# A change to a kernel

A Trainium2 kernel in Tile for eight cores. Each change is traced through the code before it is run; then its result is given, and at the end why.

## The inputs

From the reference program:

~~~python
D_MODEL = 1024
BATCH = 1
SEQ = 128
DEPTH = 1
DEC_BATCH = 1
DEC_SEQ = 1024
PAST_LEN = 128
GRID_W = 64
N_HEADS_A = 8
HEAD_K = 128
HEAD_V = 128
D_A = N_HEADS_A * HEAD_V
N_GROUPS_B = 4
GROUP_B = 128
D_B = N_GROUPS_B * GROUP_B
CHUNK = 32
EPS = 1e-6
SPLITS = (D_A, 2 * D_A, 3 * D_A, 4 * D_A, 5 * D_A, 5 * D_A + D_B, 5 * D_A + 2 * D_B,
          5 * D_A + 2 * D_B + D_MODEL)
D_IN = 5 * D_A + 2 * D_B + 2 * D_MODEL
kernel_name = "hgrn2_fnet_gated_diffusion_step"
_drawn_inputs = setup_float32
def setup_float32(seed: int = 0) -> dict:
    key = jax.random.key(0)
    ks = jax.random.split(key, 16)
    D = D_MODEL
    f32 = jnp.float32
    return {
        "x_prompt": jax.random.normal(ks[0], (BATCH, SEQ, D), f32),
        "x_sample": jax.random.normal(ks[1], (DEC_BATCH, DEC_SEQ, D), f32),
        "state_hgrn": 0.3 * jax.random.normal(ks[2], (DEC_BATCH, DEPTH, 2, N_HEADS_A, HEAD_K, HEAD_V), f32),
        "c": jax.random.normal(ks[3], (DEC_BATCH, D), f32),
        "c_ctx": jax.random.normal(ks[4], (D,), f32),
        "norm_w": 1.0 + 0.01 * jax.random.normal(ks[5], (DEPTH, D), f32),
        "w_ada": 0.5 * D ** -0.5 * jax.random.normal(ks[6], (DEPTH, D, 3 * D), f32),
        "b_ada": 0.02 * jax.random.normal(ks[7], (DEPTH, 3 * D), f32),
        "w_in": D ** -0.5 * jax.random.normal(ks[8], (DEPTH, D, D_IN), f32),
        "lb_raw": 0.5 * jax.random.normal(ks[9], (DEPTH, 2, D_A), f32),
        "gnorm_w": 1.0 + 0.01 * jax.random.normal(ks[10], (DEPTH, D_A), f32),
        "w_pa": D_A ** -0.5 * jax.random.normal(ks[11], (DEPTH, D_A, D), f32),
        "w_pb": D_B ** -0.5 * jax.random.normal(ks[12], (DEPTH, D_B, D), f32),
        "w_o": D ** -0.5 * jax.random.normal(ks[13], (DEPTH, D, D), f32),
        "final_norm_w": 1.0 + 0.01 * jax.random.normal(ks[14], (D,), f32),
    }
def setup_float32(seed=0):
    import zlib
    import numpy as np
    out = dict(_drawn_inputs(seed))
    spreads = {}
    factors = {'state_hgrn': 200.0, 'norm_w': 16.872, 'gnorm_w': 200.0, 'final_norm_w': 179.858}
    for name, (base, spread) in spreads.items():
        noise = np.random.default_rng([zlib.crc32(name.encode()), seed]).standard_normal(out[name].shape)
        drawn = base * np.exp(spread * noise) if base else spread * noise
        out[name] = __import__('jax').numpy.asarray(drawn.astype(out[name].dtype))
    for name, factor in factors.items():
        out[name] = (out[name] * factor).astype(out[name].dtype)
    return out
def setup_inputs():
    return {k: jnp.asarray(v).astype(jnp.bfloat16) for k, v in setup_float32(0).items()}
~~~

## The kernel

This version passes the check below. Parts that the changes do not touch are left out, as marked.

~~~python
import numpy as np
import ml_dtypes
import concourse.bass as bass
from concourse import mybir
from concourse.libnrt import PhysicalAddress
from concourse.replica_groups import get_dma_mask_from_physical, logical_to_physical_core_id
BF = mybir.dt.bfloat16
F32 = mybir.dt.float32
U8 = mybir.dt.uint8
AF = mybir.ActivationFunctionType
ALU = mybir.AluOpType
ALL = ("core_a", "core_b", "hbm")
EPS = 1e-6
T = 1152
NCH = 9
GROUPS = [list(range(8))]
# ... lines 17 to 23 left out
def _tables():
# ... lines 25 to 29 left out
        return np.concatenate([np.sin(a), np.cos(a)], axis=-1).astype(bf)
    def dft(n, scale):
        j = np.arange(n)
        a = 2 * np.pi * ((j[:, None] * j[None, :]) % n) / n
        return (np.cos(a) * scale), (np.sin(a) * scale)
    cl, sl = dft(1024, 1 / 32.0)
    cp, sp = dft(128, 1 / np.sqrt(128.0))
    cc, sc = dft(128, 1 / np.sqrt(128.0))
    chan = np.concatenate(
# ... lines 39 to 50 stand in the diff
    fl[:, 0:513] = cl[:, 0:513]
    fl[:, 520:1032] = sl[:, 0:512]
    return {
        "posr": emb(16),
        "posc": np.tile(emb(64), (2, 1)),
# ... lines 56 to 63 left out
def _arms(tc):
    for arm in tc.SwitchCoreId([mybir.EngineType.Pool], n=128):
        me = arm.logical % 8
        phys = [logical_to_physical_core_id(arm.logical - me + r, arm.node_id_4, trn_type="TRN2") for r in range(8)]
        yield me, [PhysicalAddress.from_phys(p) for p in phys], [get_dma_mask_from_physical(arm.pa.phys, p) for p in phys]
def split_engines(me, legal):
    free = 0xFFFF
    masks = {}
# ... lines 72 to 74 left out
        masks[r] = sum(got)
        free &= ~masks[r]
    return masks
def exchange(tc, cc, sem, pieces):
    for me, pa, legal in _arms(tc):
        masks = split_engines(me, legal)
        cc.remote_dma_fused(
            [
                bass.RemoteDMATransfer(
                    dma_engine_mask=masks[r],
                    pieces=[
                        ([bass.Src(src)], [bass.Dst(dst, rid=pa[r].rid, pnc=pa[r].pnc, write_sem=sem.sem)])
                        for src, dst in pieces(me, r)
                    ],
                )
                for r in range(8)
            ]
        )
def kernel(tc, ins, outs):
    nc = tc.nc
    pid = nc.partition_id()
    tab = {k: nc.inline_tensor(v, name="tab_" + k) for k, v in _tables().items()}
# ... lines 97 to 101 left out
    with ExitStack() as es:
        sb = es.enter_context(tc.sbuf_pool(name="sb", bufs=1))
        wk = es.enter_context(tc.sbuf_pool(name="wk", bufs=2))
        px_cm = tc.sbuf_pool(name="px", bufs=1)
        px = px_cm.__enter__()
        ps = es.enter_context(tc.psum_pool(name="ps", bufs=4))
        def bank(shape, dt=F32, tag="s"):
            return ps.tile(shape, dt, tag=tag, name="bank")
        onesm = sb.tile([128, 128], BF, name="onesm")
# ... lines 111 to 117 left out
        xt = sb.tile([128, 1024], BF, name="xt")
        rown = px.tile([128, 512], BF, name="rown")
        nc.sync.dma_start(out=xt[:], in_=xs_d[0].rearrange("(h r i) f -> h r i f", h=2, r=8)[:, bass.ds(pid, 1)])
        nc.sync.dma_start(
            out=rown[:],
            in_=tab["posr"][:, :].rearrange("(h r) f -> h r f", h=2)[:, bass.ds(pid, 1), :].broadcast_to([2, 64, 512]),
# ... lines 124 to 140 stand in the diff
            t = wbig[:, i, :].rearrange("p (k c) -> p k c", c=128)
            c0 = 0
            d = None
            for col, n in segs:
                d = nc.sync.dma_start(
                    out=t[:, :, c0 : c0 + n], in_=w_in[0, :, bass.ds(col, n)].rearrange("(k p) c -> p k c", p=128)
# ... lines 147 to 167 stand in the diff
            pt = bank([128, 8, 128], BF)
            for k in range(8):
                nc.tensor.transpose(pt[:, k, :], xn[:, k * 128 : k * 128 + 128], ident[:])
# ... lines 171 to 238 stand in the diff
        w_za, _ = wseg(5, (pid * 128 + 4096, 128))
        w_ga, _ = wseg(6, (pid * 128 + 6144, 128))
        w_gb, _ = wseg(7, (pid * 128 + 7168, 128))
        s0 = sb.tile([128, 2, 128], BF, name="s0")
        nc.sync.dma_start(out=s0[:], in_=ins["state_hgrn"][0, 0, :, 0].rearrange("d c v -> c d v"))
        chan = sb.tile([128, 128], BF, name="chan")
        nc.sync.dma_start(out=chan[:], in_=tab["chan"][bass.ds(pid % 2, 1), :, :].rearrange("a p c -> p (a c)"))
        px_cm.__exit__(None, None, None)
        pf_cm = tc.sbuf_pool(name="pf", bufs=1, reuse_waits="tile")
        pf = pf_cm.__enter__()
        fl = pf.tile([128, 8, 1040], BF, name="fl")
        cp = sb.tile([128, 256], BF, name="cp")
        gn_b = sb.tile([128, 1], BF, name="gn_b")
# ... lines 252 to 258 stand in the diff
                for k in range(8):
                    r = ht[:, k, t0 : t0 + n]
                    o = p[:, 0:n]
                    if perm:
                        r = r.rearrange("p (c j s) -> p c s j", j=4, s=32)
                        o = o.rearrange("p (c s j) -> p c s j", j=4, s=32)
                    nc.tensor.matmul(o, w[:, k, :], r, start=k == 0, stop=k == 7)
                evac(p[:, 0:n], t0, n)
        qs = sb.tile([128, T], BF, name="qs")
        f_f = sb.tile([128, T], F32, name="f_f")
        f_b = sb.tile([128, T], F32, name="f_b")
        g_f = sb.tile([128, T], BF, name="g_f")
        g_b = sb.tile([128, T], BF, name="g_b")
        ks_f = sb.tile([128, T], BF, name="ks_f")
        ks_b = sb.tile([128, T], BF, name="ks_b")
        qp_f = sb.tile([128, T], BF, name="qp_f")
        qp_b = sb.tile([128, T], BF, name="qp_b")
        ksum = sb.tile([128, T], BF, name="ksum")
        za = sb.tile([128, T], BF, name="za")
        zb = sb.tile([64, T], BF, name="zb")
        ut = sb.tile([128, T], BF, name="ut")
        vt = sb.tile([128, 9, 128], BF, name="vt")
        vtp = sb.tile([128, 9, 128], BF, name="vtp")
        ya_a = sb.tile([128, 8, 80], BF, name="ya_a")
        ya_b = sb.tile([128, 8, 64], BF, name="ya_b")
        yb = sb.tile([64, 8, 144], BF, name="yb")
        gates = sb.tile([128, 8, 2, 144], BF, name="gates")
        def by_token_owner(t, t0):
            return {0: t[:, :, 0:64], 512: t[:, :, 80:144], 1024: t[:, :, 64:80]}[t0]
        def as3(ap, t0):
            return ap.rearrange("p (s t) -> p s t", s=8)
        def silu_evac(dst):
            def f(p, t0, n):
                sg = wk.tile([128, 512], BF, name="sg")
                nc.scalar.activation(sg[:, 0:n], p, AF.Sigmoid)
                nc.vector.tensor_mul(dst[:, t0 : t0 + n], sg[:, 0:n], p)
            return f
        def forget_evac(f_, g_, k_):
            def f(p, t0, n):
                nc.scalar.activation(f_[:, t0 : t0 + n], p, AF.Sigmoid)
                nc.scalar.activation(k_[:, t0 : t0 + n], p, AF.Sigmoid, scale=-1.0)
                nc.vector.tensor_copy(g_[:, t0 : t0 + n], f_[:, t0 : t0 + n])
            return f
        def gate_evac(comp):
            def f(p, t0, n):
                nc.scalar.activation(by_token_owner(gates[:, :, comp, :], t0), as3(p, t0), AF.Sigmoid)
            return f
        def uz_evac(p, t0, n):
            nc.scalar.copy(ut[64:128, t0 : t0 + n], p[64:128])
# ... lines 308 to 317 stand in the diff
                    return bass.RemoteDMATransfer(
                        dma_engine_mask=mask,
                        srcs=[bass.Src(a) for a in src_dst[:1]],
                        dsts=[bass.Dst(src_dst[1] if src_dst else None, rid=pa[r].rid, pnc=pa[r].pnc, write_sem=cc.sems[0].sem)],
                    )
# ... lines 323 to 325 left out
            cc.wait_inc(cc.sems[0], 30, acquire=[ut[0:64]])
        nc.vector.tensor_copy(fl[0:1, 0, 0:1], ut[0:1, 0:1])
        nc.sync.dma_start(out=fl[:], in_=tab["fl"][:, :].rearrange("(k p) c -> p k c", p=128))
        nc.sync.dma_start(out=cp[:], in_=tab["cp"][:, :])
        xpown = pf.tile([16, 1024], BF, name="xpown")
        nc.sync.dma_start(out=xpown[:], in_=xp_d[0, bass.ds(pid * 16, 16), :])
        fnw = pf.tile([128, 1024], BF, name="fnw")
# ... lines 333 to 473 stand in the diff
            p = bank([128, 8, 128], BF)
            for n in range(8):
                nc.tensor.transpose(p[:, n, :], kk[:, n * 128 : n * 128 + 128], ident[:])
            nc.tensor.transpose(pk8[:, d, :], kk[:, 1024:1152], ident[:])
            cp_ = (nc.scalar.copy, nc.vector.tensor_copy)[d]
# ... lines 479 to 481 left out
        stf = [s0[:, 0, :], s0[:, 1, :]]
        newst = sb.tile([128, 2, 128], BF, name="newst")
        for g in range(4):
            p = bank([128, 2, 2, 128])
            for i in range(2):
                st = 2 * g + i
                for d in range(2):
                    n = 8 if st == 7 else st if d == 0 else 7 - st
                    nc.tensor.matmul(p[:, i, d, :], kt[d][:, n, :], vtp[:, n, :], start=True, stop=True)
            for i in range(2):
                st = 2 * g + i
                if st == 7:
                    nc.scalar.copy(newst[:], p[:, i])
# ... lines 495 to 509 stand in the diff
            if nn == 128:
                b = bank([128, 2, 128], tag=tag)
                p, pq = b[:, 0, :], b[:, 1, :]
            else:
                p, pq = bank([128, 512], tag=tag), bank([128, 512], tag=tag)
# ... lines 515 to 525 left out
            r1 = wk.tile([128, 512], F32, name="r1")
            nc.scalar.activation(r1[:, 0:nn], pq[:, 0:nn], AF.Ln, bias=epsc[:])
            nc.scalar.activation(r1[:, 0:nn], r1[:, 0:nn], AF.Exp, scale=-0.5)
            o1 = wk.tile([128, 512], BF, name="o1")
            nc.vector.scalar_tensor_tensor(o1[:, 0:nn], p[:, 0:nn], gn[:], r1[:, 0:nn], op0=ALU.mult, op1=ALU.mult)
# ... lines 531 to 565 stand in the diff
            nc.tensor.transpose(p[:, k, :], xt[:, k * 128 : k * 128 + 128], ident[:])
        nc.scalar.copy(xot[:, :, 0:64], p[:, :, 0:64])
        nc.scalar.copy(xot[:, :, 80:144], p[:, :, 64:128])
        p = bank([128, 8, 16], BF)
        for k in range(8):
            nc.tensor.transpose(p[:, k, :], xpown[:, k * 128 : k * 128 + 128], ident[0:16, 0:16])
        nc.scalar.copy(xot[:, :, 64:80], p[:])
        rcg = sb.tile([128, 8, 2, 144], BF, name="rcg")
        stall = sb.tile([128, 8, 2, 128], BF, name="stall")
        rca_a = sb.tile([128, 8, 80], BF, name="rca_a")
        rca_b = sb.tile([128, 8, 64], BF, name="rca_b")
        rcb = sb.tile([128, 4, 144], BF, name="rcb")
        with tc.collective(
# ... lines 579 to 589 stand in the diff
            cc.wait_inc(cc.sems[2], 16, acquire=[rca_a[:]])
            cc.wait_inc(cc.sems[3], 16, acquire=[rca_b[:]])
            cc.wait_inc(cc.sems[4], 16, acquire=[rcb[:]])
        gtb = f_f[:].rearrange("p (q c) -> p q c", c=144)
        for v, c0, n in ((0, 0, 64), (1, 64, 16), (0, 80, 64)):
# ... lines 595 to 597 left out
            nc.sync.dma_start(out=wo[:, k, :], in_=ins["w_o"][0, k * 128 : k * 128 + 128, :])
        mg = ks_f[:].rearrange("p (q c) -> p q c", c=144)
        m1 = ks_b[:].rearrange("p (q c) -> p q c", c=144)
        m2 = g_f[:].rearrange("p (q c) -> p q c", c=144)
        z = g_b[:].rearrange("p (q c) -> p q c", c=144)
# ... lines 603 to 608 stand in the diff
                for d in range(4):
                    w0 = (d0 + d) * 128
                    for k in range(8):
# ... lines 612 to 628 stand in the diff
                p = bank([128, 4, n])
                for d in range(4):
                    w0 = (d0 + d) * 128
                    for k in range(8):
                        nc.tensor.matmul(p[:, d, :], wo[:, k, w0 : w0 + 128], mg[:, k, c0 : c0 + n], start=k == 0, stop=k == 7)
                sl = (slice(None), slice(d0, d0 + 4), slice(c0, c0 + n))
                nc.vector.tensor_mul(z[sl], p[:], gtb[sl])
                nc.vector.tensor_add(z[sl], z[sl], xot[sl])
            p = bank([128, 1024], BF, tag="p")
            for k in range(8):
                nc.tensor.transpose(p[0:n, k * 128 : k * 128 + 128], z[:, k, c0 : c0 + n], ident[:])
            junk = wk.tile([128, 1024], BF, name="junk")
            s2 = wk.tile([128, 1], F32, name="s2")
            nc.scalar.activation(junk[0:n, :], p[0:n, :], AF.Square, accum_out=s2[0:n, :])
            zf = wk.tile([128, 1024], BF, name="xn")
            nc.vector.tensor_mul(zf[0:n, :], p[0:n, :], fnw[0:n, :])
            s3 = wk.tile([128, 1], F32, name="s3")
# ... lines 646 to 656 stand in the diff
        def to_rank0(cc, near, far, src, dst):
            for me, pa, legal in _arms(tc):
                if me:
                    cc.remote_dma_fused(
                        [
                            bass.RemoteDMATransfer(
                                dma_engine_mask=legal[0],
                                srcs=[bass.Src(src)],
                                dsts=[bass.Dst(dst[:, me], rid=pa[0].rid, pnc=pa[0].pnc, write_sem=(near if me < 4 else far).sem)],
# ... lines 666 to 668 left out
                else:
                    cc.wait_entry_barrier(synchronizes=[dst])
                    cc.wait_inc(near, sum(bin(legal[r]).count("1") for r in range(1, 4)), acquire=[dst[:, 1:4]])
                    cc.wait_inc(far, sum(bin(legal[r]).count("1") for r in range(4, 8)), acquire=[dst[:, 4:8]])
        with tc.collective(replica_groups=GROUPS, shared_outs=[ysall_a, ysall_b], sems=4) as cc:
            to_rank0(cc, cc.sems[0], cc.sems[1], ys_a[:], ysall_a)
            out_proj(80, 64, ys_b)
            to_rank0(cc, cc.sems[2], cc.sems[3], ys_b[:], ysall_b)
# ... lines 677 to 690 left out
~~~

## The check

Each version is built for the chip and then run in the instruction-level simulator with its race detector on. The run must end, and the outputs must be finite and agree with the reference within bounds. A version can fail by a data race, a semaphore race, a deadlock, NaN or inf, wrong values, a read of memory that it has not written, or a refusal by the build. The simulator fills memory that was never written with NaN and refuses most reads of bytes that still belong to an earlier tile. Tile gives a tile its slot at its first write; tiles of one tag take their slots in the order in which the code first writes them, while other ready work may be reordered; a deadlock over slots is found when the kernel is built.

## Change 1, to the kernel above

~~~diff
--- before.py
+++ after.py
@@ -39,12 +39,12 @@
         [cc.reshape(128, 2, 64), -sc.reshape(128, 2, 64)], axis=2
     ).transpose(1, 0, 2)
     s = np.arange(32)
-    masks = np.zeros((6, 32, 32), np.uint8)
+    masks = np.zeros((11, 32, 32), np.uint8)
     masks[0] = np.eye(32)
     for i, m in enumerate((1, 2, 4, 8, 16)):
         same = (s[:, None] // (2 * m)) == (s[None, :] // (2 * m))
-        diff = (s[:, None] // m) != (s[None, :] // m)
-        masks[i + 1] = same & diff
+        masks[2 * i + 1] = same & (s[:, None] // m < s[None, :] // m)
+        masks[2 * i + 2] = same & (s[:, None] // m > s[None, :] // m)
     masks = np.tile(masks.transpose(1, 0, 2), (4, 1, 1))
     chan = np.stack([np.concatenate([chan[e][64 * (1 - e) : 64 * (2 - e)], chan[e][64 * e : 64 * e + 64]]) for e in range(2)])
     fl = np.zeros((1024, 1040))
@@ -124,17 +124,17 @@
         )
         posc = sb.tile([128, 512], BF, name="posc")
         nc.scalar.dma_start(out=posc[:], in_=tab["posc"][:, :])
-        cvec = sb.tile([16, 128], BF, name="cvec")
-        nc.scalar.dma_start(out=cvec[0:8, :], in_=ins["c"][0, :].rearrange("(k p) -> k p", p=128))
-        nc.scalar.dma_start(out=cvec[8:16, :], in_=ins["c_ctx"][:].rearrange("(k p) -> k p", p=128))
         ident = sb.tile([128, 128], BF, name="ident")
-        nc.sync.dma_start(out=ident[:], in_=tab["ident"][:, :])
+        nc.scalar.dma_start(out=ident[:], in_=tab["ident"][:, :])
+        cvec = sb.tile([24, 128], BF, name="cvec")
+        for i, row in enumerate((ins["c"][0, :], ins["c_ctx"][:], ins["norm_w"][0, :])):
+            nc.scalar.dma_start(out=cvec[8 * i : 8 * i + 8, :], in_=row.rearrange("(k p) -> k p", p=128))
+        bada = sb.tile([1, 384], BF, name="bada")
+        nc.sync.dma_start(out=bada[:], in_=ins["b_ada"][:, :])
         wada = px.tile([128, 8, 384], BF, name="wada")
         wada_d = ins["w_ada"][0].rearrange("(k p) m -> p k m", p=128)
         nc.sync.dma_start(out=wada[:, 0:4], in_=wada_d[:, 0:4])
         nc.sync.dma_start(out=wada[:, 4:8], in_=wada_d[:, 4:8])
-        bada = sb.tile([1, 384], BF, name="bada")
-        nc.sync.dma_start(out=bada[:], in_=ins["b_ada"][:, :])
         xp = px.tile([128, 1024], BF, name="xp")
         wbig = sb.tile([128, 8, 1024], BF, name="wbig")
         def wseg(i, *segs):
@@ -147,21 +147,32 @@
                 )
                 c0 += n
             return t, d
-        w_ff, _ = wseg(0, (pid * 128 + 1024, 128))
+        w_q, _ = wseg(0, (pid * 128, 128))
         identf = sb.tile([16, 16], F32, name="identf")
         nc.sync.dma_start(out=identf[:], in_=tab["identf"][:, :])
-        nw_b = sb.tile([128, 8], BF, name="nw_b")
-        nc.sync.dma_start(out=nw_b[:], in_=ins["norm_w"][0, :].rearrange("(k p) -> p k", p=128))
         nc.sync.dma_start(out=xp[:], in_=xp_d[0])
         pw = bank([128, 128], tag="p")
-        for _ in range(44):
-            nc.tensor.matmul(pw[:], onesm[:], onesm[:], start=True, stop=True)
-        def normed(x, name):
+        def spin(n):
+            for _ in range(n):
+                nc.tensor.matmul(pw[:], onesm[:], onesm[:], start=True, stop=True)
+        spin(36)
+        pc = bank([128, 24], BF)
+        tc.keep_in_program_order(nc.tensor.transpose(pc[:], cvec[:], ident[0:24, 0:24]))
+        csig = sb.tile([128, 16], F32, name="csig")
+        nc.scalar.activation(csig[:], pc[:, 0:16], AF.Sigmoid)
+        csil = sb.tile([128, 8, 2], BF, name="csil")
+        nw_b = sb.tile([128, 8], F32, name="nw_b")
+        spin(14)
+        def normed(x, name, first=()):
             junk = wk.tile([128, 1024], BF, name="junk")
-            ss = sb.tile([128, 1], F32, name="ss_" + name)
-            nc.scalar.activation(junk[:], x[:], AF.Square, accum_out=ss[:])
+            ss = sb.tile([128, 2], F32, name="ss_" + name)
+            for h in (1, 0):
+                nc.scalar.activation(
+                    junk[:, h * 512 : h * 512 + 512], x[:, h * 512 : h * 512 + 512], AF.Square, accum_out=ss[:, h : h + 1]
+                )
             rstd = sb.tile([128, 1], F32, name="rstd_" + name)
-            nc.vector.tensor_scalar(rstd[:], ss[:], 1.0 / 1024, EPS, op0=ALU.mult, op1=ALU.add)
+            nc.vector.tensor_add(rstd[:], ss[:, 0:1], ss[:, 1:2])
+            nc.vector.tensor_scalar(rstd[:], rstd[:], 1.0 / 1024, EPS, op0=ALU.mult, op1=ALU.add)
             nc.gpsimd.tensor_tensor(rstd[:], rstd[:], nhalf[:, 0:1], op=ALU.pow)
             xn = wk.tile([128, 1024], BF, name="xn")
             nc.vector.tensor_scalar(xn[:], x[:], rstd[:], None, op0=ALU.mult)
@@ -171,68 +182,72 @@
             return pt
         nc.vector.tensor_add(xt[:, 512:1024], xt[:, 512:1024], posc[:])
         nc.vector.tensor_add(xt[:, 0:512], xt[:, 0:512], rown[:])
-        pt = normed(xt, "s")
-        xg = px.tile([128, 8, 128], BF, name="xg")
-        nc.vector.tensor_copy(xg[:, 0:4], pt[:, 0:4])
-        nc.scalar.copy(xg[:, 4:8], pt[:, 4:8])
-        xall = px.tile([128, 8, 8, 128], BF, name="xall")
-        pc = bank([128, 16], BF)
-        nc.tensor.transpose(pc[:], cvec[:], ident[0:16, 0:16])
-        csig = sb.tile([128, 16], F32, name="csig")
-        nc.scalar.activation(csig[:], pc[:], AF.Sigmoid)
-        csil = sb.tile([128, 8, 2], BF, name="csil")
         nc.vector.tensor_mul(
-            csil[:].rearrange("p k v -> p v k"), csig[:].rearrange("p (v k) -> p v k", v=2), pc[:].rearrange("p (v k) -> p v k", v=2)
+            csil[:].rearrange("p k v -> p v k"),
+            csig[:].rearrange("p (v k) -> p v k", v=2),
+            pc[:, 0:16].rearrange("p (v k) -> p v k", v=2),
         )
-        pm = bank([2, 384])
-        for k in range(8):
-            nc.tensor.matmul(pm[:], csil[:, k, :], wada[:, k, :], start=k == 0, stop=False)
+        nc.vector.tensor_copy(nw_b[:], pc[:, 16:24])
         ones1 = sb.tile([1, 2], BF, name="ones1")
         nc.vector.memset(ones1[:], 1.0)
-        nc.tensor.matmul(pm[:], ones1[:], bada[:], start=False, stop=True)
+        pm = bank([2, 384], tag="p")
+        nc.tensor.matmul(pm[:], ones1[:], bada[:], start=True, stop=False)
+        for k in range(4):
+            nc.tensor.matmul(pm[:], csil[:, k, :], wada[:, k, :], start=False, stop=False)
+        pt = normed(xt, "s")
+        xg = px.tile([128, 2, 8, 64], BF, name="xg")
+        nc.vector.tensor_copy(xg[:, 0], pt[:, :, 0:64])
+        nc.scalar.copy(xg[:, 1], pt[:, :, 64:128])
+        xall = px.tile([128, 2, 8, 8, 64], BF, name="xall")
+        for k in range(4, 8):
+            nc.tensor.matmul(pm[:], csil[:, k, :], wada[:, k, :], start=False, stop=k == 7)
         mrow = sb.tile([2, 384], F32, name="mrow")
         nc.scalar.copy(mrow[:], pm[:])
+        spin(36)
         mall = sb.tile([16, 384], F32, name="mall")
-        with tc.collective(replica_groups=GROUPS, shared_outs=[mall[:], xall[:]], sems=2) as cc:
-            i0 = cc.remote_dma_broadcast_einops(mall[:], mrow[:], remote_sem=cc.sems[0], repeat="R p c -> S (R p) c")
-            i1 = cc.remote_dma_broadcast_einops(xall[:], xg[:], remote_sem=cc.sems[1], repeat="R p k t -> S p R k t")
-            cc.wait_inc(cc.sems[0], i0, acquire=[mall[:]])
-            cc.wait_inc(cc.sems[1], i1, acquire=[xall[:]])
-        pmt = bank([128, 3, 16])
+        with tc.collective(replica_groups=GROUPS, shared_outs=[mall[:], xall[:]], sems=3) as cc:
+            i0 = cc.remote_dma_broadcast_einops(xall[:, 0], xg[:, 0], remote_sem=cc.sems[0], repeat="R p k t -> S p R k t")
+            i1 = cc.remote_dma_broadcast_einops(mall[:], mrow[:], remote_sem=cc.sems[1], repeat="R p c -> S (R p) c")
+            i2 = cc.remote_dma_broadcast_einops(xall[:, 1], xg[:, 1], remote_sem=cc.sems[2], repeat="R p k t -> S p R k t")
+            nc.gpsimd.tensor_copy(wbig[0:1, 1, 0:1], mrow[0:1, 0:1])
+            cc.wait_inc(cc.sems[0], i0, acquire=[xall[:, 0]])
+            cc.wait_inc(cc.sems[1], i1, acquire=[mall[:]])
+            cc.wait_inc(cc.sems[2], i2, acquire=[xall[:, 1]])
+        pmt = bank([128, 3, 16], tag="p")
         for j in range(3):
             nc.tensor.transpose(pmt[:, j, :], mall[:, j * 128 : j * 128 + 128], identf[:])
         modt = sb.tile([128, 2, 24], F32, name="modt")
+        amul = sb.tile([128, 2, 8], F32, name="amul")
         for v in range(2):
             nc.vector.tensor_copy(
                 modt[:, v, :].rearrange("p (r j) -> p j r", j=3), pmt[:].rearrange("p j (r v) -> p j r v", v=2)[:, :, :, v]
             )
-        amul = sb.tile([128, 2, 8], F32, name="amul")
-        for v in range(2):
             nc.vector.scalar_tensor_tensor(
                 amul[:, v, :], modt[:, v, 8:16], 1.0, nw_b[:], op0=ALU.add, op1=ALU.mult
             )
         ht = sb.tile([128, 8, T], BF, name="ht")
         pp = normed(xp, "p")
-        for k in range(8):
-            nc.vector.tensor_scalar(
-                ht[:, k, 1024:1152], pp[:, k, :], amul[:, 1, k : k + 1], modt[:, 1, k : k + 1], op0=ALU.mult, op1=ALU.add
-            )
-        for h in range(2):
+        def modulate(h):
             for k in range(8):
-                src = xall[:, :, k, h * 64 : h * 64 + 64]
+                src = xall[:, h, :, k, :]
                 dst = ht[:, k, h * 512 : h * 512 + 512].rearrange("p (r i) -> p r i", r=8)
                 sc, sh = amul[:, 0, k : k + 1], modt[:, 0, k : k + 1]
                 if k in (2, 5):
                     nc.scalar.activation(dst, src, AF.Identity, bias=sh, scale=sc)
                 else:
                     nc.vector.tensor_scalar(dst, src, sc, sh, op0=ALU.mult, op1=ALU.add)
-        nc.vector.tensor_copy(wbig[0:1, 1, 0:1], xall[0:1, 0, 0, 0:1])
-        w_fb, gate = wseg(1, (pid * 128 + 2048, 128))
+        modulate(0)
+        for k in range(8):
+            nc.vector.tensor_scalar(
+                ht[:, k, 1024:1152], pp[:, k, :], amul[:, 1, k : k + 1], modt[:, 1, k : k + 1], op0=ALU.mult, op1=ALU.add
+            )
+        modulate(1)
+        w_ff, gate = wseg(1, (pid * 128 + 1024, 128))
         es.enter_context(tc.issue_after(gate.ins))
-        w_q, _ = wseg(2, (pid * 128, 128))
+        w_fb, _ = wseg(2, (pid * 128 + 2048, 128))
         w_uz, _ = wseg(3, (pid * 64 + 5632, 64), (pid * 64 + 5120, 64))
         w_v, _ = wseg(4, (pid * 128 + 3072, 128))
-        masks = sb.tile([128, 6, 32], U8, name="masks")
+        masks = sb.tile([128, 11, 32], U8, name="masks")
         nc.sync.dma_start(out=masks[:], in_=tab["masks"][:, :, :])
         perm = sb.tile([128, 128], BF, name="perm")
         nc.sync.dma_start(out=perm[:], in_=tab["perm"][:, :])
@@ -252,7 +267,7 @@
         nc.sync.dma_start(out=gn_b[:], in_=ins["gnorm_w"][0, :].unsqueeze(1))
         wpb = sb.tile([128, 4, 1024], BF, name="wpb")
         wpa = sb.tile([128, 8, 1024], BF, name="wpa")
-        spans = ((0, 512), (512, 512), (1024, 128))
+        spans = ((0, 512), (1024, 128), (512, 512))
         def proj(w, evac, perm=False, only=None):
             for t0, n in spans if only is None else (spans[only],):
                 p = bank([128, 512], tag="p")
@@ -308,10 +323,122 @@
             sg = wk.tile([128, 512], BF, name="sg")
             nc.scalar.activation(sg[0:64, 0:n], p[0:64], AF.Sigmoid)
             nc.vector.tensor_mul(zb[:, t0 : t0 + n], sg[0:64, 0:n], p[0:64])
+        proj(w_q, silu_evac(qs), True)
         proj(w_ff, forget_evac(f_f, g_f, ks_f), True)
-        proj(w_fb, forget_evac(f_b, g_b, ks_b), True)
-        proj(w_q, silu_evac(qs), True)
-        proj(w_uz, uz_evac)
+        def proj_v(c0):
+            n = min(4, 9 - c0)
+            p = bank([128, 4, 128], tag="p")
+            for j in range(n):
+                for k in range(8):
+                    nc.tensor.matmul(
+                        p[:, j, :], ht[:, k, (c0 + j) * 128 : (c0 + j) * 128 + 128], w_v[:, k, :], start=k == 0, stop=k == 7
+                    )
+            nc.scalar.copy(vt[:, c0 : c0 + n, :], p[:, 0:n, :])
+            p = bank([128, 4, 128], tag="p")
+            nc.tensor.matmul(p[:, 0:n, :], perm[:], vt[:, c0 : c0 + n, :], start=True, stop=True)
+            nc.scalar.copy(vtp[:, c0 : c0 + n, :], p[:, 0:n, :])
+        attd = sb.tile([128, 9, 32], BF, name="attd")
+        attf = sb.tile([128, 9, 128], BF, name="attf")
+        nc.gpsimd.memset(attd[:], 0.0)
+        def blk(t, n, j):
+            return t[:, n * 128 : n * 128 + 128].rearrange("p (s j) -> p j s", j=4)[:, j, :]
+        def half(t, n, j):
+            return t[:, n * 128 : n * 128 + 128].rearrange("p (s j) -> p j s", j=4)[:, 2 * j : 2 * j + 2, :]
+        def chunk(t, n):
+            return t[:, n * 128 : n * 128 + 128].rearrange("p (s j) -> p j s", j=4)
+        def place(idx, p):
+            nc.vector.copy_predicated(attd[:], masks[:, idx, :].unsqueeze(1).broadcast_to([128, 9, 32]), p[:])
+        def views(m):
+            nbh = 16 // m if m <= 16 else 1
+            if m <= 16:
+                return (
+                    lambda t: t[:].rearrange("p (b h i j) -> p h b i j", h=2, i=m, j=4),
+                    lambda t: t[:].rearrange("p (b h j) -> p h b j", h=2, j=4),
+                    lambda a: a.unsqueeze(2).broadcast_to([128, 9 * nbh, m, 4]),
+                )
+            if m == 32:
+                return (
+                    lambda t: t[:].rearrange("p (n s c h) -> p h n s c", h=2, c=2, s=32),
+                    lambda t: t[:].rearrange("p (n c h) -> p h n c", h=2, c=2),
+                    lambda a: a.unsqueeze(2).broadcast_to([128, 9, 32, 2]),
+                )
+            return (
+                lambda t: t[:].rearrange("p (n s h i) -> p h n s i", h=2, i=2, s=32),
+                lambda t: t[:].rearrange("p (n h) -> p h n", h=2),
+                lambda a: a.unsqueeze(2).unsqueeze(3).broadcast_to([128, 9, 32, 2]),
+            )
+        fs, gs, kss, qps = (f_f, f_b), (g_f, g_b), (ks_f, ks_b), (qp_f, qp_b)
+        tob = [{}, {}]
+        tot = [None, None]
+        levels = (1, 2, 4, 8, 16, 32, 64)
+        def totals(d):
+            nc.vector.tensor_mul(qps[d][:], qs[:], gs[d][:])
+            cur = fs[d]
+            tob[d][1] = gs[d]
+            for m in levels:
+                nb = T // (2 * m)
+                _, tv, _ = views(m)
+                v = tv(cur)
+                nt = sb.tile([128, nb], F32, name=f"tot{d}_{m}")
+                nsh = nt[:] if m == 64 else nt[:].rearrange("p (b j) -> p b j", j=4 if m <= 16 else 2)
+                nc.gpsimd.tensor_mul(nsh, v[:, 0], v[:, 1])
+                cur = nt
+                if m < 64:
+                    tob[d][2 * m] = sb.tile([128, nb], BF, name=f"tob{d}_{m}")
+                    nc.scalar.copy(tob[d][2 * m][:], nt[:])
+            tot[d] = cur
+        def level(d, li):
+            m = levels[li]
+            kk, qq = kss[d], qps[d]
+            hq = 1 - d
+            if m <= 16:
+                p = bank([128, 9, 32])
+                for n in range(NCH):
+                    for j in range(4):
+                        nc.tensor.matmul(p[j * 32 : j * 32 + 32, n, :], blk(kk, n, j), blk(qq, n, j), start=True, stop=True)
+            elif m == 32:
+                p = bank([128, 9, 32])
+                for n in range(NCH):
+                    for j in (d, d + 2):
+                        nc.tensor.matmul(p[j * 32 : j * 32 + 32, n, :], blk(kk, n, j), blk(qq, n, j ^ 1), start=True, stop=True)
+                for j in (d, d + 2):
+                    eng = nc.scalar.copy if j < 2 else nc.vector.tensor_copy
+                    eng(attf[j * 32 : j * 32 + 32, :, (j ^ 1) * 32 : (j ^ 1) * 32 + 32], p[j * 32 : j * 32 + 32])
+            else:
+                for n0, nn in ((0, 8), (8, 1)):
+                    p = bank([128, 8, 64])
+                    for n in range(n0, n0 + nn):
+                        for j in (2 * d, 2 * d + 1):
+                            nc.tensor.matmul(
+                                p[j * 32 : j * 32 + 32, n - n0, :], blk(kk, n, j), half(qq, n, hq), start=True, stop=True
+                            )
+                    eng = nc.scalar.copy if d else nc.vector.tensor_copy
+                    eng(attf[d * 64 : d * 64 + 64, n0 : n0 + nn, hq * 64 : hq * 64 + 64], p[d * 64 : d * 64 + 64, 0:nn])
+            lr, tv, bc = views(m)
+            kv, qv, t = lr(kk), lr(qq), tv(tob[d][m])
+            nc.vector.tensor_mul(kv[:, 1 - hq], kv[:, 1 - hq], bc(t[:, hq]))
+            nc.vector.tensor_mul(qv[:, hq], qv[:, hq], bc(t[:, 1 - hq]))
+            if m <= 16:
+                place(2 * li + 1 + d, p)
+        nc.gpsimd.tensor_copy(ksum[:], ks_f[:])
+        totals(0)
+        za_ = lambda i: proj(w_za, silu_evac(za), only=i)
+        ga_ = lambda i: proj(w_ga, gate_evac(0), only=i)
+        gb_ = lambda i: proj(w_gb, gate_evac(1), only=i)
+        uz_ = lambda i: proj(w_uz, uz_evac, only=i)
+        fb_ = lambda i: proj(w_fb, forget_evac(f_b, g_b, ks_b), True, only=i)
+        fb_(0)
+        level(0, 0)
+        fb_(1)
+        fb_(2)
+        level(0, 1)
+        totals(1)
+        nc.vector.tensor_add(ksum[:], ksum[:], ks_b[:])
+        uz_(0)
+        level(0, 2)
+        level(1, 0)
+        uz_(1)
+        uz_(2)
         with tc.collective(replica_groups=GROUPS, shared_outs=[ut[0:64]], sems=1) as cc:
             for me, pa, legal in _arms(tc):
                 def to(r, mask, *src_dst):
@@ -333,141 +460,32 @@
         nc.sync.dma_start(out=fnw[:], in_=ins["final_norm_w"][:].unsqueeze(0).broadcast_to([128, 1024]))
         nc.sync.dma_start(out=wpa[:], in_=ins["w_pa"][0].rearrange("(k p) c -> p k c", p=128))
         nc.sync.dma_start(out=wpb[:], in_=ins["w_pb"][0].rearrange("(k p) c -> p k c", p=128))
-        def proj_v(c0):
-            n = min(4, 9 - c0)
-            p = bank([128, 4, 128], tag="p")
-            for j in range(n):
-                for k in range(8):
-                    nc.tensor.matmul(
-                        p[:, j, :], ht[:, k, (c0 + j) * 128 : (c0 + j) * 128 + 128], w_v[:, k, :], start=k == 0, stop=k == 7
-                    )
-            nc.scalar.copy(vt[:, c0 : c0 + n, :], p[:, 0:n, :])
-            p = bank([128, 4, 128], tag="p")
-            nc.tensor.matmul(p[:, 0:n, :], perm[:], vt[:, c0 : c0 + n, :], start=True, stop=True)
-            nc.scalar.copy(vtp[:, c0 : c0 + n, :], p[:, 0:n, :])
-        nc.vector.tensor_mul(qp_f[:], qs[:], g_f[:])
-        nc.vector.tensor_mul(qp_b[:], qs[:], g_b[:])
-        nc.vector.tensor_add(ksum[:], ks_f[:], ks_b[:])
-        attd = sb.tile([128, 9, 32], BF, name="attd")
-        attf = sb.tile([128, 9, 128], BF, name="attf")
-        nc.gpsimd.memset(attd[:], 0.0)
-        def blk(t, n, j):
-            return t[:, n * 128 : n * 128 + 128].rearrange("p (s j) -> p j s", j=4)[:, j, :]
-        def half(t, n, j):
-            return t[:, n * 128 : n * 128 + 128].rearrange("p (s j) -> p j s", j=4)[:, 2 * j : 2 * j + 2, :]
-        def chunk(t, n):
-            return t[:, n * 128 : n * 128 + 128].rearrange("p (s j) -> p j s", j=4)
-        def diag_level(idx, kk, qq):
-            p = bank([128, 9, 32])
-            for n in range(NCH):
-                for j in range(4):
-                    nc.tensor.matmul(p[j * 32 : j * 32 + 32, n, :], blk(kk, n, j), blk(qq, n, j), start=True, stop=True)
-            return lambda: nc.vector.copy_predicated(
-                attd[:], masks[:, idx, :].unsqueeze(1).broadcast_to([128, 9, 32]), p[:]
-            )
-        fill = [lambda i=i: proj(w_za, silu_evac(za), only=i) for i in range(3)]
-        fill += [lambda i=i: proj(w_ga, gate_evac(0), only=i) for i in range(2)]
-        fill += [lambda c0=c0: proj_v(c0) for c0 in (0, 4, 8)]
-        fill += [lambda: proj(w_ga, gate_evac(0), only=2)]
-        fill += [lambda i=i: proj(w_gb, gate_evac(1), only=i) for i in range(3)]
-        late = diag_level(0, ksum, qs)
-        tot_f, tot_b = f_f, f_b
-        tob_f, tob_b = g_f, g_b
-        for li, m in enumerate((1, 2, 4, 8, 16, 32, 64)):
-            nb = T // (2 * m)
-            if m <= 16:
-                nbh = 16 // m
-                def lr(t):
-                    v = t[:].rearrange("p (b h i j) -> p h b i j", h=2, i=m, j=4)
-                    return v[:, 0], v[:, 1]
-                def tv(t):
-                    v = t[:].rearrange("p (b h j) -> p h b j", h=2, j=4)
-                    return v[:, 0], v[:, 1]
-                def bc(a):
-                    return a.unsqueeze(2).broadcast_to([128, 9 * nbh, m, 4])
-            elif m == 32:
-                def lr(t):
-                    v = t[:].rearrange("p (n s c h) -> p h n s c", h=2, c=2, s=32)
-                    return v[:, 0], v[:, 1]
-                def tv(t):
-                    v = t[:].rearrange("p (n c h) -> p h n c", h=2, c=2)
-                    return v[:, 0], v[:, 1]
-                def bc(a):
-                    return a.unsqueeze(2).broadcast_to([128, 9, 32, 2])
-            else:
-                def lr(t):
-                    v = t[:].rearrange("p (n s h i) -> p h n s i", h=2, i=2, s=32)
-                    return v[:, 0], v[:, 1]
-                def tv(t):
-                    v = t[:].rearrange("p (n h) -> p h n", h=2)
-                    return v[:, 0], v[:, 1]
-                def bc(a):
-                    return a.unsqueeze(2).unsqueeze(3).broadcast_to([128, 9, 32, 2])
-            qf_l, qf_r = lr(qp_f)
-            qb_l, qb_r = lr(qp_b)
-            kf_l, kf_r = lr(ks_f)
-            kb_l, kb_r = lr(ks_b)
-            if m <= 16:
-                qc = wk.tile([128, T], BF, name="qc")
-                kc = wk.tile([128, T], BF, name="kc")
-                qc_l, qc_r = lr(qc)
-                kc_l, kc_r = lr(kc)
-                nc.vector.tensor_copy(qc_r, qf_r)
-                nc.scalar.copy(qc_l, qb_l)
-                nc.vector.tensor_copy(kc_l, kf_l)
-                nc.scalar.copy(kc_r, kb_r)
-                late, now = diag_level(li + 1, kc, qc), late
-            elif m == 32:
-                p32 = bank([128, 9, 32])
-                for n in range(NCH):
-                    for j in range(4):
-                        kk, qq = (ks_f, qp_f) if j % 2 == 0 else (ks_b, qp_b)
-                        nc.tensor.matmul(p32[j * 32 : j * 32 + 32, n, :], blk(kk, n, j), blk(qq, n, j ^ 1), start=True, stop=True)
-                for j in range(4):
-                    eng = nc.scalar.copy if j % 2 else nc.vector.tensor_copy
-                    eng(attf[j * 32 : j * 32 + 32, :, (j ^ 1) * 32 : (j ^ 1) * 32 + 32], p32[j * 32 : j * 32 + 32])
-            else:
-                for n0, nn in ((0, 8), (8, 1)):
-                    p64 = bank([128, 8, 64])
-                    for n in range(n0, n0 + nn):
-                        for j in range(4):
-                            kk, qq = (ks_f, qp_f) if j < 2 else (ks_b, qp_b)
-                            nc.tensor.matmul(
-                                p64[j * 32 : j * 32 + 32, n - n0, :], blk(kk, n, j), half(qq, n, 1 - j // 2), start=True, stop=True
-                            )
-                    for j in range(2):
-                        eng = nc.scalar.copy if j % 2 else nc.vector.tensor_copy
-                        eng(
-                            attf[j * 64 : j * 64 + 64, n0 : n0 + nn, (j ^ 1) * 64 : (j ^ 1) * 64 + 64],
-                            p64[j * 64 : j * 64 + 64, 0:nn],
-                        )
-            tf_l, tf_r = tv(tot_f)
-            tb_l, tb_r = tv(tot_b)
-            hf_l, hf_r = tv(tob_f)
-            hb_l, hb_r = tv(tob_b)
-            nc.vector.tensor_mul(qf_r, qf_r, bc(hf_l))
-            nc.vector.tensor_mul(qb_l, qb_l, bc(hb_r))
-            nc.vector.tensor_mul(kf_l, kf_l, bc(hf_r))
-            nc.vector.tensor_mul(kb_r, kb_r, bc(hb_l))
-            ntf = sb.tile([128, nb], F32, name=f"totf{m}")
-            ntb = sb.tile([128, nb], F32, name=f"totb{m}")
-            nsh = lambda t: t[:] if m == 64 else t[:].rearrange("p (b j) -> p b j", j=4 if m <= 16 else 2)
-            nc.gpsimd.tensor_mul(nsh(ntf), tf_l, tf_r)
-            nc.gpsimd.tensor_mul(nsh(ntb), tb_l, tb_r)
-            tot_f, tot_b = ntf, ntb
-            if m < 64:
-                tob_f = sb.tile([128, nb], BF, name=f"tobf{m}")
-                tob_b = sb.tile([128, nb], BF, name=f"tobb{m}")
-                nc.scalar.copy(tob_f[:], ntf[:])
-                nc.scalar.copy(tob_b[:], ntb[:])
-            if m <= 16:
-                now()
-            elif m == 32:
-                late()
-            for _ in range({1: 2, 2: 1, 4: 1, 8: 1, 32: 1, 64: 2}.get(m, 0)):
-                fill.pop(0)()
+        level(0, 3)
+        level(1, 1)
+        p = bank([128, 9, 32])
+        for n in range(NCH):
+            for j in range(4):
+                nc.tensor.matmul(p[j * 32 : j * 32 + 32, n, :], blk(ksum, n, j), blk(qs, n, j), start=True, stop=True)
+        place(0, p)
+        ga_(0)
+        level(0, 4)
+        level(1, 2)
+        proj_v(0)
+        level(0, 5)
+        level(1, 3)
+        proj_v(4)
+        proj_v(8)
+        level(0, 6)
+        level(1, 4)
+        ga_(1)
+        ga_(2)
+        level(1, 5)
         for j in range(4):
             nc.scalar.copy(attf[j * 32 : j * 32 + 32, :, j * 32 : j * 32 + 32], attd[j * 32 : j * 32 + 32])
+        gb_(0)
+        level(1, 6)
+        gb_(1)
+        gb_(2)
         kt = (g_f[:].rearrange("p (n c) -> p n c", c=128), g_b[:].rearrange("p (n c) -> p n c", c=128))
         pk8 = bank([128, 2, 128], BF)
         for d, kk in enumerate((ks_f, ks_b)):
@@ -495,15 +513,43 @@
                     continue
                 for d in range(2):
                     n, nxt = (st, st + 1) if d == 0 else (7 - st, 6 - st)
-                    tot = (tot_f, tot_b)[d]
+                    totd = tot[d]
                     cur = wk.tile([128, 128], F32, name=f"st{d}")
                     nc.vector.scalar_tensor_tensor(
-                        cur[:], stf[d], tot[:, n : n + 1], p[:, i, d, :], op0=ALU.mult, op1=ALU.add
+                        cur[:], stf[d], totd[:, n : n + 1], p[:, i, d, :], op0=ALU.mult, op1=ALU.add
                     )
                     nc.scalar.copy(stb[:, d, nxt, :], cur[:])
                     stf[d] = cur[:]
-        while fill:
-            fill.pop(0)()
+        for i in range(3):
+            za_(i)
+        uc = qs[:].rearrange("p (n c) -> p n c", c=128)
+        for c0 in (0, 4, 8):
+            n = min(4, 9 - c0)
+            p = bank([128, 4, 128], tag="p")
+            for j in range(n):
+                nc.tensor.matmul(p[:, j, :], ut[:, (c0 + j) * 128 : (c0 + j) * 128 + 128], chan[:], start=True, stop=True)
+            nc.scalar.copy(uc[:, c0 : c0 + n, :], p[:, 0:n, :])
+        peo = bank([128, 512], tag="p")
+        pe_, po_ = peo[0:64], peo[64:128]
+        p5 = bank([64, 129], tag="p")
+        for i in range(8):
+            st, sp = i == 0, i == 7
+            nc.tensor.matmul(pe_, uc[:, i, 0:64], fl[:, i, 0:512], start=st, stop=sp)
+            nc.tensor.matmul(po_, uc[:, i, 64:128], fl[:, i, 520:1032], start=st, stop=sp)
+        for i in range(8):
+            st, sp = i == 0, i == 7
+            nc.tensor.matmul(p5[:, 128:129], uc[:, i, 0:64], fl[:, i, 512:513], start=st, stop=sp)
+        nc.tensor.matmul(p5[:, 0:128], uc[:, 8, 0:64], cp[:, 0:128], start=True, stop=False)
+        nc.tensor.matmul(p5[:, 0:128], uc[:, 8, 64:128], cp[:, 128:256], start=False, stop=True)
+        osb = pf.tile([64, 512], F32, name="osb")
+        nc.scalar.copy(osb[:], po_)
+        yf = ksum[0:64]
+        nc.vector.tensor_add(yf[:, 0:512], pe_, osb[:])
+        nc.vector.tensor_sub(yf[:, 513:1024], peo[0:64, 511:0:-1], osb[:, 511:0:-1])
+        nc.scalar.copy(yf[:, 512:513], p5[:, 128:129])
+        nc.scalar.copy(yf[:, 1024:1152], p5[:, 0:128])
+        for t0, n in spans:
+            nc.vector.tensor_mul(by_token_owner(yb, t0), as3(zb[:, t0 : t0 + n], t0), as3(yf[:, t0 : t0 + n], t0))
         gn = sb.tile([128, 1], F32, name="gn")
         nc.vector.tensor_copy(gn[:], gn_b[:])
         def head_out(t0, nn, dst, tag):
@@ -531,35 +577,8 @@
             nc.vector.tensor_mul(dst, as3(o1[:, 0:nn], t0), as3(za[:, t0 : t0 + nn], t0))
         tc.keep_in_program_order(nc.scalar.preload_act_table_set("natural_log_exp_and_others"))
         head_out(1024, 128, ya_a[:, :, 64:80], "s")
-        head_out(0, 512, ya_a[:, :, 0:64], "s")
-        uc = qs[:].rearrange("p (n c) -> p n c", c=128)
-        for c0 in (0, 4, 8):
-            n = min(4, 9 - c0)
-            p = bank([128, 4, 128], tag="p")
-            for j in range(n):
-                nc.tensor.matmul(p[:, j, :], ut[:, (c0 + j) * 128 : (c0 + j) * 128 + 128], chan[:], start=True, stop=True)
-            nc.scalar.copy(uc[:, c0 : c0 + n, :], p[:, 0:n, :])
-        pe_ = bank([64, 512], tag="p")
-        for i in range(8):
-            nc.tensor.matmul(pe_[:], uc[:, i, 0:64], fl[:, i, 0:512], start=i == 0, stop=i == 7)
-        po_ = bank([64, 512], tag="p")
-        p5 = bank([64, 129], tag="p")
-        for i in range(8):
-            st, sp = i == 0, i == 7
-            nc.tensor.matmul(po_[:], uc[:, i, 64:128], fl[:, i, 520:1032], start=st, stop=sp)
-            nc.tensor.matmul(p5[:, 128:129], uc[:, i, 0:64], fl[:, i, 512:513], start=st, stop=sp)
-        nc.tensor.matmul(p5[:, 0:128], uc[:, 8, 0:64], cp[:, 0:128], start=True, stop=False)
-        nc.tensor.matmul(p5[:, 0:128], uc[:, 8, 64:128], cp[:, 128:256], start=False, stop=True)
-        osb = pf.tile([64, 512], F32, name="osb")
-        nc.scalar.copy(osb[:], po_[:])
-        yf = ksum[0:64]
-        nc.vector.tensor_add(yf[:, 0:512], pe_[:], osb[:])
-        nc.vector.tensor_sub(yf[:, 513:1024], pe_[:, 511:0:-1], osb[:, 511:0:-1])
-        nc.scalar.copy(yf[:, 512:513], p5[:, 128:129])
-        nc.scalar.copy(yf[:, 1024:1152], p5[:, 0:128])
-        for t0, n in spans:
-            nc.vector.tensor_mul(by_token_owner(yb, t0), as3(zb[:, t0 : t0 + n], t0), as3(yf[:, t0 : t0 + n], t0))
-        head_out(512, 512, ya_b[:], "p")
+        head_out(0, 512, ya_a[:, :, 0:64], "p")
+        head_out(512, 512, ya_b[:], "s")
         xot = pf.tile([128, 8, 144], BF, name="xot")
         p = bank([128, 8, 128], BF)
         for k in range(8):
@@ -579,11 +598,11 @@
             replica_groups=GROUPS, shared_outs=[rcg[:], stall[:], rca_a[:], rca_b[:], rcb[:]], sems=5
         ) as cc:
             exchange(tc, cc, cc.sems[0], lambda me, r: [(gates[:, r], rcg[:, me])])
-            exchange(tc, cc, cc.sems[2], lambda me, r: [(ya_a[:, r], rca_a[:, me])])
-            exchange(tc, cc, cc.sems[3], lambda me, r: [(ya_b[:, r], rca_b[:, me])])
             exchange(
                 tc, cc, cc.sems[4], lambda me, r: [(yb[:, r], rcb[64 * (me % 2) : 64 * (me % 2) + 64, me // 2])]
             )
+            exchange(tc, cc, cc.sems[2], lambda me, r: [(ya_a[:, r], rca_a[:, me])])
+            exchange(tc, cc, cc.sems[3], lambda me, r: [(ya_b[:, r], rca_b[:, me])])
             inc = cc.remote_dma_broadcast_einops(stall[:], newst[:], remote_sem=cc.sems[1], repeat="R p d v -> S p R d v")
             cc.wait_inc(cc.sems[0], 16, acquire=[rcg[:]])
             cc.wait_inc(cc.sems[1], inc, acquire=[stall[:]])
@@ -603,6 +622,14 @@
         ys_a = sb.tile([80, 1024], BF, name="ys_a")
         ys_b = sb.tile([64, 1024], BF, name="ys_b")
         halves = ((0, 80, rca_a, ys_a), (80, 64, rca_b, ys_b))
+        def merge_b():
+            for d0, dn in ((0, 3), (3, 3), (6, 2)):
+                p = bank([128, 3, 144], tag="p")
+                for d in range(dn):
+                    w0 = (d0 + d) * 128
+                    for k in range(4):
+                        nc.tensor.matmul(p[:, d, :], wpb[:, k, w0 : w0 + 128], rcb[:, k, :], start=k == 0, stop=k == 3)
+                nc.vector.tensor_mul(m2[:, d0 : d0 + dn, :], rcg[:, d0 : d0 + dn, 1, :], p[:, 0:dn])
         def merge_a(c0, n, rca):
             for d0 in (0, 4):
                 p = bank([128, 4, n])
@@ -612,17 +639,6 @@
                         nc.tensor.matmul(p[:, d, :], wpa[:, k, w0 : w0 + 128], rca[:, k, :], start=k == 0, stop=k == 7)
                 sl = (slice(None), slice(d0, d0 + 4), slice(c0, c0 + n))
                 nc.vector.tensor_mul(m1[sl], rcg[:, d0 : d0 + 4, 0, c0 : c0 + n], p[:])
-        def merge_b(c0, n):
-            for d0 in (0, 4):
-                p = bank([128, 4, n], tag="p")
-                for d in range(4):
-                    w0 = (d0 + d) * 128
-                    for k in range(4):
-                        nc.tensor.matmul(
-                            p[:, d, :], wpb[:, k, w0 : w0 + 128], rcb[:, k, c0 : c0 + n], start=k == 0, stop=k == 3
-                        )
-                sl = (slice(None), slice(d0, d0 + 4), slice(c0, c0 + n))
-                nc.vector.tensor_mul(m2[sl], rcg[:, d0 : d0 + 4, 1, c0 : c0 + n], p[:])
                 nc.vector.tensor_add(mg[sl], m1[sl], m2[sl])
         def out_proj(c0, n, y):
             for d0 in (0, 4):
@@ -646,11 +662,10 @@
             nc.vector.tensor_scalar(s3[0:n, :], s2[0:n, :], 1.0 / 1024, EPS, op0=ALU.mult, op1=ALU.add)
             nc.gpsimd.tensor_tensor(s3[0:n, :], s3[0:n, :], nhalf[0:n, 0:1], op=ALU.pow)
             nc.vector.tensor_scalar(y[:], zf[0:n, :], s3[0:n, :], None, op0=ALU.mult)
+        merge_b()
         merge_a(0, 80, rca_a)
+        out_proj(0, 80, ys_a)
         merge_a(80, 64, rca_b)
-        merge_b(0, 80)
-        out_proj(0, 80, ys_a)
-        merge_b(80, 64)
         tc.keep_in_program_order(nc.vector.tensor_copy(stall[0:1, 0, 0, 0:1], stall[0:1, 0, 0, 0:1]))
         ysall_a = ht[0:80, :, 0:1024]
         ysall_b = wpa[0:64]
~~~

### Trace

**1. Inventory, in diff order.**
- `masks` goes from 6 to 11 planes, one per level and direction.
- `ident` moves to the scalar queue; `cvec` becomes [24,128] with `norm_w`; `bada` loads earlier.
- wbig slot 0 is now w_q; `spin` writes `pw` (tag p); `pc` is [128,24] (tag s); `nw_b` is F32; `ss` is [128,2].
- `pm` moves to tag p and starts with the bias matmul. `xg`/`xall` are half-major. The first collective has 3 sems and a Pool copy into wbig. `pmt` is tag p.
- `modulate(h)`; wbig slots 1 and 2 become w_ff and w_fb; `masks` tile [128,11,32]; `spans` reordered.
- The scan becomes `totals(d)`/`level(d, li)`, interleaved with projections; `ksum` is built in two steps.
- The state loop uses `tot[d]`. FNet moves before `head_out`, with `pe_`/`po_` sharing one bank.
- Exchange order; `merge_b` once over 144 columns; the mg add moves into `merge_a`.

**2. Masks.** For i=0..4 the planes are 2i+1 (row block < column block) and 2i+2 (row block > column block). `place(2 * li + 1 + d, p)` uses 1..10 for li 0..4, so the last index fits. Rows are keys, columns queries. d=0 scales left keys and right queries, so row < column is right; d=1 is the reverse. Plane 0 stays the eye.

**3. Conditioning vector.** Three DMAs fill rows 0:8, 8:16, 16:24 of `cvec`, so the transpose with `ident[0:24, 0:24]` reads written bytes. `pc` holds 24 two-byte elements, an even unit-step run, which the paired transpose writes place correctly. `pc[:, 16:24]` is norm_w as [p,k], the layout the removed DMA gave. The csil multiply has one PSUM input.

**4. The pm group.** Does anything break the accumulation? Order: bias `start=True, stop=False`, k=0..3, then the `normed` transposes, then k=4..7 with stop at 7. The transposes write `pt`, tag s, another bank. Per the Trainium skill's PSUM page a start clears only its own bank and quadrants, so pm's bits survive.

**5. PSUM slots.** Two tags of 4 banks fill all 8. Tag p: pw (live to the last `spin(36)`), pm, pmt, then projections. None of pw's matmuls needs a later p tile. Tag s: pc, pt, pp, all drained by plain copies or multiplies. No cycle.

**6. First collective.** `xg[:, 0]` is `pt[:, :, 0:64]`, [128,8,64]; `xall[:, 0]` is [128,8,8,64], matching "p R k t". `modulate` reads `xall[:, h, :, k, :]` = [128,8,64] into dst "p r i": the same tokens as the former `h * 64` slice. Three sems carry one broadcast each, and each has its own wait acquiring the right buffer. The Pool copy between reads only `mrow`, complete by the tracked ACT copy, so it cannot block the waits. It writes wbig slot 1 before `wseg(1)` overwrites that, preserving the DMA gate.

**7. Norm.** Both columns of `ss` are written (h=1, then 0) before `tensor_add(rstd...)`; the scalings follow on F32. Correct.

**8. totals.** m=1: f_f viewed b=144, h=2, j=4; nt has 576. m=16: cur has 72, nt 36. m=32: cur 36 as n=9,c=2,h=2, nt 18. m=64: cur 18, nt 9. `tob[d]` gets keys 1,2,...,64. The state loop needs `tot[d]` columns 0..7; 9 exist.

**9. level arithmetic.** d=0, hq=1: `kv[:, 0]` times t[:,1], `qv[:, 1]` times t[:,0], the former qf_r/kf_l rules. d=1 mirrors them. Does dropping the qc/kc merge corrupt blocks? The product has extra unmasked pairs, but the directional mask copies only the wanted half, and the matmuls are traced before the in-place multiplies. At m=32, d=0 does j=0,2 and d=1 j=1,3; only the written quadrants are evacuated. At m=64, d=0 writes and reads p[0:64], d=1 p[64:128], with nn=8 then 1. No unwritten PSUM is read.

**10. Call order.** d=0 levels run 0,1,2,3,4,5,6; d=1 levels run 0,1,2,3,4,5,6. `totals(0)` precedes `level(0,0)`; `fb_(0..2)` precede `totals(1)`, which precedes `level(1,0)`. `ksum` copies ks_f before `level(0,0)` scales it, and adds ks_b before `level(1,0)`. attd reaches attf after `level(1,4)` and `place(0, p)`. attf gets 4 diagonal blocks, 4 from m=32 and two 64-squares: complete. g_f and g_b become `kt` after their last reads as tob[1].

**11. Projection coverage.** uz 0,1,2 precede the ut collective. ga 0,1,2, gb 0,1,2, za 0..2, and proj_v 0,4,8 each appear once, before their consumers. Reordered spans keep keys 0, 512, 1024 in `by_token_owner`.

**12. FNet in one bank.** Do interleaved starts destroy each other? `pe_` takes partitions 0:64, `po_` 64:128. The zero region is per bank and quadrant, so each start clears only its own two quadrants; the PSUM page calls groups in different quadrants independent. Full K=128 means column tiles, not conflicting row tiles. `osb` takes partitions 64:128 into 0:64 on ScalarE: both ranges start on a quadrant boundary, and input and output carry separate start addresses; the Trainium skill states no explicit shift rule. The vector add then has one PSUM and one SBUF input, both at partition 0. The reversed slice has 511 elements, matching 513:1024. Tile serializes ACT and DVE on the shared bank.

**13. Overlays.** `uc` overwrites qs after `blk(qs, ...)`; `yf` overwrites ksum after the same matmuls. `head_out` lines 515-525 are left out; `head_out(512, ...)` formerly ran after both overlays, so those two tiles are not its operands there. Sigmoid work is all traced before the Ln/Exp preload.

**14. head_out tags.** (0,512) takes two p banks, (512,512) two s banks, within four each.

**15. Tail.** Exchange order is the same on all cores, with separate sems. `merge_b`: 3*144*4 = 1728 bytes, under 2048; dn 3,3,2 covers 8, and only `p[:, 0:dn]` is read. It runs before `merge_a`, which writes m1 then `mg = m1 + m2`. mg columns 0:80 precede `out_proj(0, 80, ys_a)`; 80:144 precede the later one. m2 overlays g_f, whose kt reads are earlier.

**16. Space.** masks grows 160 bytes; the removed qc/kc tags free 9216. It shrinks.

**17. Weighing.** No fault was found. The riskiest new access is `po_` in partitions 64:128 of the bank it shares with `pe_`, copied down to partition 0; the per-quadrant clear closes the accumulation question, with a little doubt left over the shifted copy. A pass is forecast.

Verdict before the run: it passes the check (chance of passing: 83 in 100).

### Result

The version passed the check.

## Why change 1 passed

A near version read memory that it had not written, or went out of bounds:

~~~text
concourse.bass_interp.WorkerFailure: Worker process crashed during simulation: 1 (exit code 1), 2 (exit code 1), 3 (exit code 1), 4 (exit code 1), 5 (exit code 1), 6 (exit code 1), 7 (exit code 1), 8 (exit code 1)
Worker 1 raised RuntimeError: Attempt to read data for psum tensor bank_503 (id: 14) accessed memory that's partially uninitialized
(The other workers' errors are in this exception's `raised`, and on stderr.)
~~~

From that version to this one:

~~~diff
--- before.py
+++ after.py
@@ -394,10 +394,7 @@
             if m <= 16:
                 p = bank([128, 9, 32])
-                side = lambda a: a.rearrange("p (b h i) -> p h b i", h=2, i=m)[:, hq]
                 for n in range(NCH):
                     for j in range(4):
-                        nc.tensor.matmul(
-                            side(p[j * 32 : j * 32 + 32, n, :]), blk(kk, n, j), side(blk(qq, n, j)), start=True, stop=True
-                        )
+                        nc.tensor.matmul(p[j * 32 : j * 32 + 32, n, :], blk(kk, n, j), blk(qq, n, j), start=True, stop=True)
             elif m == 32:
                 p = bank([128, 9, 32])
~~~

The place most easily broken is the new per-direction PSUM tile in `level`. For m <= 16 only one half of each block pair is wanted, but `place` hands all of `p[:]` to `copy_predicated` over [128, 9, 32]. The line that keeps it right is `nc.tensor.matmul(p[j * 32 : j * 32 + 32, n, :], blk(kk, n, j), blk(qq, n, j), start=True, stop=True)`: 9 chunks times 4 quadrants write every one of the 288 columns on all 128 partitions, and the directional mask then drops the unwanted products.

The near version wrote `side(p[...])`, with `[:, hq]` selecting 16 of each 32 columns. The other 16 were unwritten while `place` still read the whole tile `p[:]`. The mask does not excuse that read: the message says the read of `bank_503` touched memory "partially uninitialized". It names only the tensor; the printed difference narrows only the writes to `p` of a level with m <= 16, and the version with the full writes passed, so that tile is the one. The rule follows from the message and the difference together: in this check a masked operand must be written in full.

At m = 32 and m = 64 only some quadrants are written, but the copies read just those: `p[j * 32 : j * 32 + 32]` and `p[d * 64 : d * 64 + 64, 0:nn]`.

The trace in hindsight. The forecast was right. Step 9 decided it: full-width matmuls, a directional mask, and evacuation limited to written quadrants. It did not state that the masked copy reads unwanted columns too, so that they must be written.

Step 13 is sound but leans on lines that are not shown: "Sigmoid work is all traced before the Ln/Exp preload" holds, but "those two tiles are not its operands there" rests on left-out `head_out` lines and an inference from the old call order. The old code did call `head_out(512, 512, ya_b[:], "p")` after both overlays, and that kernel passed the check, so the inference is sound.

Two steps are false in detail, without harm to the forecast. Step 6 says "preserving the DMA gate", but the gate changed: the old copy read `xall` and so waited for the broadcast to arrive, while the new one reads only `mrow`, and the load into slot 1 of `wbig` no longer waits for `xall`. Step 5 says "all drained by plain copies or multiplies", but `pc` is also read by a Sigmoid activation and `pp` by a multiply and add.

The pass settles the shared bank and the shifted `osb` copy of step 12 for the simulator; on a chip, not run.

To carry over. When a change narrows which columns a matmul writes in a PSUM tile, check the full extent that a later predicated copy reads, since a mask does not make unwritten elements unread.
